# A change to a kernel

A Trainium2 kernel in Tile for eight cores. Each change is traced through the code before it is run; then its result is given, and at the end why.

## The inputs

From the reference program:

~~~python
D_MODEL = 2048
BATCH = 1
SEQ = 256
DEPTH = 1
DA_HEADS = 8
DA_HEAD_DIM = 64
DA_V_DIM = 2 * DA_HEAD_DIM
DA_QK_WIDTH = DA_HEADS * 2 * DA_HEAD_DIM
DA_V_WIDTH = DA_HEADS * DA_V_DIM
ROPE_THETA = 500000.0
ROPE_DIM = DA_HEAD_DIM // 4
Q_BLOCK = 128
RW_HEADS = 16
RW_HEAD_DIM = 64
RW_WIDTH = RW_HEADS * RW_HEAD_DIM
DECAY_LORA = 64
AAA_LORA = 64
GATE_LORA = 160
GN_EPS = 64e-5
N_BRANCH = 2
N_EXPERTS = 16
EXPERT_FF = 1024
CAPACITY_FACTOR = 2
RMS_EPS = 1e-6
DA_COLS = 2 * DA_QK_WIDTH + DA_V_WIDTH
RW_COLS = 3 * RW_WIDTH + 2 * DECAY_LORA + 2 * AAA_LORA + GATE_LORA
GATE_COLS = N_BRANCH * D_MODEL
IN_COLS = DA_COLS + RW_COLS + GATE_COLS
RW_SPLITS = tuple(int(v) for v in np.cumsum(
    [RW_WIDTH, RW_WIDTH, RW_WIDTH, DECAY_LORA, DECAY_LORA, AAA_LORA, AAA_LORA]))
kernel_name = "hybrid_diffattn_rwkv7_ecmoe_encoder"
~~~

The reference program's inputs, by name, type and shape, before any split over the cores:

~~~text
x: bfloat16 [1, 256, 2048]
attn_norm_g: bfloat16 [1, 2048]
w_in: bfloat16 [1, 2048, 10656]
q_norm_g: bfloat16 [1, 64]
k_norm_g: bfloat16 [1, 64]
lambda_q1: bfloat16 [1, 64]
lambda_k1: bfloat16 [1, 64]
lambda_q2: bfloat16 [1, 64]
lambda_k2: bfloat16 [1, 64]
subln_g: bfloat16 [1, 128]
shift_mu: bfloat16 [1, 3488]
w0_f: bfloat16 [1, 1024]
w2_f: bfloat16 [1, 64, 1024]
w0_b: bfloat16 [1, 1024]
w2_b: bfloat16 [1, 64, 1024]
a0_f: bfloat16 [1, 1024]
a2_f: bfloat16 [1, 64, 1024]
a0_b: bfloat16 [1, 1024]
a2_b: bfloat16 [1, 64, 1024]
g2: bfloat16 [1, 160, 1024]
k_k: bfloat16 [1, 1024]
k_a: bfloat16 [1, 1024]
r_k: bfloat16 [1, 16, 64]
ln_x_w: bfloat16 [1, 1024]
ln_x_b: bfloat16 [1, 1024]
w_branch_a: bfloat16 [1, 1024, 2048]
w_branch_b: bfloat16 [1, 1024, 2048]
w_out: bfloat16 [1, 2048, 2048]
ffn_norm_g: bfloat16 [1, 2048]
w_router: bfloat16 [1, 2048, 16]
w_gate_e: bfloat16 [1, 16, 2048, 1024]
w_up_e: bfloat16 [1, 16, 2048, 1024]
w_down_e: bfloat16 [1, 16, 1024, 2048]
~~~

## The kernel

This version passes the check below. Parts that the changes do not touch are left out, as marked.

~~~python
import numpy as np
import ml_dtypes
from concourse import mybir
import concourse.bass as bass
from concourse.libnrt import PhysicalAddress, logical_to_physical_core_id, get_dma_mask_from_physical
from concourse.kernels.custom_comms.operand import DstId, remote_transfer
AF = mybir.ActivationFunctionType
OP = mybir.AluOpType
AX = ("core_a", "core_b", "hbm")
BF = mybir.dt.bfloat16
F32 = mybir.dt.float32
XA = mybir.AxisListType.X
ALL = [list(range(8))]
CDEC = float(np.exp(-0.5))
def input_shard_spec():
    col = (None, None, AX)
    vec = (None, AX)
    spec = {n: vec for n in ("w0_f", "w0_b", "a0_f", "a0_b", "k_k", "k_a", "ln_x_w", "ln_x_b")}
    spec["r_k"] = (None, AX, None)
    for n in ("w2_f", "w2_b", "a2_f", "a2_b", "g2", "w_branch_a", "w_branch_b", "w_out"):
        spec[n] = col
    spec["w_router"] = (None, AX, None)
    for n in ("w_gate_e", "w_up_e", "w_down_e"):
        spec[n] = (None, AX, None, None)
    return spec
def _consts():
# ... lines 27 to 45 left out
    iota = np.tile(np.arange(32)[None], (128, 1))
# ... lines 47 to 54 left out
def kernel(tc, ins, outs):
    nc = tc.nc
    pid = nc.sync.partition_id()
    pidg = nc.gpsimd.partition_id()
    par, parg, part, parv = pid % 2, pidg % 2, nc.tensor.partition_id() % 2, nc.vector.partition_id() % 2
    cb_np, cf_np, rep_np, e16_np = _consts()
    cb_d, cf_d, rep_d, e16_d = (nc.inline_tensor(a, name=n) for a, n in ((cb_np, "cbt"), (cf_np, "cft"), (rep_np, "rept"), (e16_np, "e16t")))
# ... lines 62 to 64 left out
    V, S, G, PE = nc.vector, nc.scalar, nc.gpsimd, nc.tensor
    ctx = []
    def pool(name, bufs, psum=False, side=None):
        kw = {} if side is None else {"side": side}
        p = tc.psum_pool(name=name, bufs=bufs) if psum else tc.sbuf_pool(name=name, bufs=bufs, reuse_waits="tile", **kw)
        ctx.append(p)
        return p.__enter__()
    def close(p):
        i = [n for n, q in enumerate(opened) if q[1] is p][0]
        ctx.remove(opened[i][0])
        opened.pop(i)[0].__exit__(None, None, None)
    opened = []
    def open_pool(*a, **k):
        p = pool(*a, **k)
        opened.append((ctx[-1], p))
        return p
# ... lines 81 to 90 left out
    def T(shape, dt=F32, name=None, p=128, at=None):
        cnt[0] += 1
        return (at or cur[0]).tile([p] + list(shape), dt, name=name or f"t{cnt[0]}")
    def TR(shape, dt, tag, bufs, p=128):
        cnt[0] += 1
        return cur[0].tile([p] + list(shape), dt, name=f"r{cnt[0]}", tag=tag, bufs=bufs)
    def BIG(shape, dt=BF):
        cnt[0] += 1
        return res.tile([128] + list(shape), dt, name=f"b{cnt[0]}", tag="big", bufs=2)
    def PS(shape, dt=F32, p=128):
        cnt[0] += 1
        return pp.tile([p] + list(shape), dt, name=f"ps{cnt[0]}", tag="ps")
    def PF(shape, dt=F32, p=128):
        cnt[0] += 1
        return pf.tile([p] + list(shape), dt, name=f"pf{cnt[0]}", tag="pf")
    def PG(shape, dt=F32, p=128):
        cnt[0] += 1
        return pg_.tile([p] + list(shape), dt, name=f"pg{cnt[0]}", tag="pg")
    def W(shape, p=None):
        cnt[0] += 1
        return (p or wp).tile([128] + list(shape), BF, name=f"w{cnt[0]}", tag="w")
    def mm(o, l, r, start=True, stop=True, **kw):
        return PE.matmul(o, l, r, start=start, stop=stop, skip_group_check=True, **kw)
    def allgather(dst, src, pat, name):
        with tc.collective(replica_groups=ALL, shared_outs=[dst], sems=1, stream=name) as cc:
            (recv,) = cc.sems
            inc = cc.remote_dma_broadcast_einops(dst, src, remote_sem=recv, repeat=pat)
            cc.wait_inc(recv, inc, acquire=[dst])
    def pair_exchange(dst, halves, name, expected_ns):
        with tc.collective(replica_groups=ALL, shared_outs=[dst], sems=1, stream=name) as cc:
            for arm in tc.SwitchCoreId([mybir.EngineType.Pool]):
                me = arm.logical % 8
                here, there = (logical_to_physical_core_id(arm.logical - me + r, arm.node_id_4, trn_type="TRN2") for r in (me, me ^ 1))
                pa = PhysicalAddress.from_phys(there)
                cc.remote_dma_fused([remote_transfer(dst_ids=[DstId(rid=pa.rid, pnc=pa.pnc)], dma_engine_mask=get_dma_mask_from_physical(here, there), remote_sem=cc.sems[0].sem, src=halves[:, (me ^ 1) % 2], dst=dst)])
            cc.wait_inc(cc.sems[0], 16, acquire=[dst], expected_ns=expected_ns)
    cb = T([512], BF, "cb")
# ... lines 128 to 130 left out
    for tt in range(2):
# ... lines 132 to 137 left out
    NV = 14
# ... lines 139 to 142 left out
    ldg(out=gn[:, 0, :], in_=ins["attn_norm_g"][0].rearrange("(p k) -> p k", k=16))
    ldg(out=vrow[12:13, 0:32], in_=mu[:, bass.ds(pidg * 32 + 3072, 32)])
    ldg(out=vrow[12:13, 32:64], in_=mu[:, bass.ds(pidg * (-32) + 3456, 32)])
    ldg(out=vrow[9:12, :], in_=mu[0, 0:3072].rearrange("(n c) -> n c", n=3)[:, bass.ds(pidg * 128, 128)])
    for n, nm in enumerate(("w0_f", "w0_b", "a0_f", "a0_b", "k_k", "k_a")):
        ldg(out=vrow[n:n + 1, :], in_=ins[nm][:, :])
# ... lines 149 to 152 left out
    todo, small = [], []
    wt = {}
    def want(key, shape, src):
        todo.append((key, shape, src))
    hist = []
    def throttle(i, cost, depth=8):
        hist.append((i, cost))
        for n in range(len(hist) - 1, -1, -1):
            depth -= hist[n][1]
            if depth < 0:
                tc.add_manual_dep(i.ins, hist[n][0].ins.name, mybir.DependencyInfo(mybir.DependencyClass.Sync, mybir.DependencyReason.DATA), reason="few loads in flight")
                break
    def after(i, j):
        tc.add_manual_dep(i.ins, j.ins.name, mybir.DependencyInfo(mybir.DependencyClass.NoSync, mybir.DependencyReason.DATA), reason="order")
    def pump(n, p=None, tiles=()):
        for i in range(min(n, len(todo))):
            key, shape, src = todo.pop(0)
            t = tiles[i].rearrange("p (a b) -> p a b", b=shape[1]) if tiles else W(shape, p)
            parts_ = 4 if shape[1] == 128 else 2
            m = shape[0] // parts_
            for h in range(parts_):
                throttle(ld(out=t[:, m * h:m * h + m, :], in_=src[:, m * h:m * h + m]), 2)
            if small and len(todo) < ntodo - 3:
                o, src = small.pop(0)
                ld(out=o, in_=src)
            wt[key] = t
    pair_w = lambda c0: wi[:, bass.ds((pid // 2) * 256 + c0, 256)].rearrange("(p k) f -> p k f", k=16)[:, bass.ds(par * 8, 8), :]
    wlo = eS.tile([128, 24, 64], BF, name="wlo", tag="wl", bufs=1)
    for n, c0 in enumerate((pid * 32 + 6144, pid * (-32) + 6528)):
        throttle(ld(out=wlo[:, 0:16, 32 * n:32 * n + 32], in_=wi[:, bass.ds(c0, 32)].rearrange("(p k) f -> p k f", k=16)), 2)
    w2s = T([8, 128], BF, "w2s", p=32, at=eS)
    g2s = T([5, 128], BF, "g2s", p=64, at=eS)
# ... lines 185 to 187 left out
    for n in (1, 0, 2):
        if n == 1:
            want(("rw", n), [16, 128], wi[:, bass.ds(pid * 128 + 3072 + 1024 * n, 128)].rearrange("(p k) f -> p k f", k=16))
        else:
            want(("rw", n), [8, 256], pair_w(3072 + 1024 * n))
    for n in range(3):
        want(("da", n), [8, 256], pair_w(1024 * n))
    for n in range(2):
        src = wi[:, bass.ds(pid * 256 + 6560 + 2048 * n, 256)].rearrange("(p k) f -> p k f", k=16)
        for half in range(2):
            want(("g", 2 * n + half), [8, 256], src[:, 8 * half:8 * half + 8, :])
    for n, nm in enumerate(("w_branch_a", "w_branch_b")):
        want(("br", n), [8, 256], ins[nm][0].rearrange("(k p) f -> p k f", p=128))
# ... lines 201 to 210 left out
    PASS = tuple((512 * n, 512) for n in range(3)) + ((1536, 256), (1792, 256))
# ... lines 212 to 219 left out
    xsl = T([2, 256], BF, "xsl", at=eL)
    small.append((xsl[:], x[:, bass.ds(pid * 256, 256)].rearrange("(a p) f -> p a f", p=128)))
    small.append((gn[:, 1, :], ins["ffn_norm_g"][0].rearrange("(p k) -> p k", k=16)))
    wr = T([2, 16], BF, "wr", at=eL)
    small.append((wr[:], ins["w_router"][0].rearrange("(j p) e -> p j e", p=128)))
    frow = T([128], BF, "frow", p=2)
    small.append((frow[:], ins["ffn_norm_g"][0, bass.ds(pid * 256, 256)].rearrange("(j p) -> j p", p=128)))
    rep = T([8, 128], BF, "rep", p=16)
    small.append((rep[:], rep_d[:, :].rearrange("p (a b) -> p a b", b=128)))
    esel = T([2, 16], BF, "esel")
    small.append((esel[:], e16_d[bass.ds(pid * 2, 2), :].flatten().rearrange("(o f) -> o f", o=1).to_broadcast([128, 32])))
    ntodo = len(todo)
    pump(3)
# ... lines 233 to 241 left out
    ZF = [T([4, 128], BF, f"ZF{d}", at=eL) for d in range(2)]
# ... lines 243 to 255 left out
    for tt in range(2):
        for kh in range(2):
# ... lines 258 to 261 left out
            nv = (8, 4, 8, 4)[2 * tt + kh]
            vcp = V.tensor_tensor(out=o[:, 0:nv], in0=ps[:, 0:nv], in1=ngf[:, 0, 8 * kh:8 * kh + nv, None].to_broadcast([128, nv, 128]), op=OP.mult)
            for k in range(nv, 8):
                S.activation(out=o[:, k], in_=ps[:, k], func=AF.Copy, scale=ngf[:, 0, 8 * kh + k:8 * kh + k + 1])
    junk = TR([3072], BF, "jk", 1)[:, 0:2048]
    jsq = S.activation(out=junk, in_=xs[:, 0, :], func=AF.Square, accum_out=ss[:, 0:1])
# ... lines 268 to 270 left out
    V.tensor_tensor(out=ss[:, 1:2], in0=ss[:, 1:2], in1=ss[:, 2:3], op=OP.add)
    def lnrsqrt(dst, src, scale, behind=None):
        V.tensor_scalar(out=dst, in0=src, scalar1=scale, scalar2=1e-6, op0=OP.mult, op1=OP.add)
        after(S.activation(out=dst, in_=dst, func=AF.Ln), behind or lnx)
        return S.activation(out=dst, in_=dst, func=AF.Exp, scale=-0.5)
    rstd = T([2], F32, "rstd", at=res)
    sg0 = S.preload_act_table_set("sigmoid_and_others")
    after(sg0, lnrsqrt(rstd[:], ss[:, 0:2], 1.0 / 2048, ln0))
    rbp = PF([2, 128])
    for tt in range(2):
        mm(rbp[:, tt, :], rstd[:, tt:tt + 1].to_broadcast([128, 128]), identf)
    rstdB = T([256], F32, "rstdB", at=res)
    V.tensor_copy(out=rstdB[:], in_=rbp[:].rearrange("p a b -> p (a b)"))
    vps = PF([NV], BF)
    PE.transpose(vps[:], vrow[:], ident[0:NV, 0:NV])
    vc = T([NV], F32, "vc", at=res)
# ... lines 287 to 297 left out
    def mix(width, n, dst, a, b, op, behind=None):
# ... lines 299 to 303 left out
        u = TR([256], F32, "u", 2, p=width)
        ua = S.activation(out=u[:], in_=pad[:, 1:257], func=AF.Copy, scale=om)
        if behind is not None:
            after(ua, behind)
        sh = TR([256], F32, "sh", 2, p=width)
        V.tensor_tensor(out=sh[:], in0=pad[:, 0:256], in1=pad[:, 2:258], op=OP.add)
        return V.scalar_tensor_tensor(out=dst, in0=sh[:], scalar=hm, in1=u[:], op0=OP.mult, op1=OP.add)
    lom = T([256], BF, "lom", p=64)
    lops = PS([256], p=64)
    for k in range(16):
        mm(lops[:], wlo[:, k, :], xT[:, k, :], k == 0, k == 15)
    loe = mix(64, 12, lom[:], lops[:], rstdB[0:64, :], OP.mult)
    lall = xs[0:64, 0, :].rearrange("p (r t) -> p r t", r=8)
    allgather(lall, lom[:], "R p f -> S p R f", "lo")
    xTf = xT[:].rearrange("p k t -> p (k t)")
    rwp = {n: TR([2, 256], F32, "x2", 8)[:] for n in (0, 2)}
    rwr = xs[:, 1, 0:1536].bitcast(F32)
    pr, pk, pv = T([256], F32, "pr"), T([256], F32, "pk"), T([256], F32, "pv")
    def partial(n, behind=None):
        ps = PS([2, 256])
        for h in range(2):
            for k in range(8):
                i = mm(ps[:, h, :], wt["rw", n][:, k, 128 * h:128 * h + 128], xTf[:, bass.ds(part * 2048 + 256 * k, 256)], k == 0, k == 7)
                if behind is not None:
                    after(i, behind)
        if n == 0:
            after(V.tensor_tensor(out=rwp[n], in0=ps[:], in1=rstdB[:, None, :].to_broadcast([128, 2, 256]), op=OP.mult), loe)
        else:
            S.activation(out=rwp[n], in_=ps[:], func=AF.Copy)
        pair_exchange(rwr[:, 256 * n:256 * n + 256], rwp[n], f"rw{n}", 3000)
        return i
    def joined(n, dst, behind=None):
        return mix(128, 9 + n, dst[:], rwr[:, 256 * n:256 * n + 256], rwp[n].rearrange("p a t -> p (a t)")[:, bass.ds(parv * 256, 256)], OP.add, behind)
    kps = PS([256])
    for k in range(16):
        mm(kps[:], wt["rw", 1][:, k, :], xT[:, k, :], k == 0, k == 15)
    mix(128, 10, pk[:], kps[:], rstdB[:], OP.mult)
    partial(0)
    mrv, mrn = T([2, 2, 128], BF, "mrv", at=eL), T([2, 2, 128], BF, "mrn", at=eL)
    G.tensor_copy(out=mrv[:, 1, 0], in_=below)
    G.tensor_tensor(out=mrv[:, 1, 1], in0=below, in1=ident, op=OP.add)
    G.tensor_scalar(out=mrv[:, 0, 1], in0=below, scalar1=-1.0, scalar2=1.0, op0=OP.mult, op1=OP.add)
    G.tensor_tensor(out=mrv[:, 0, 0], in0=mrv[:, 0, 1], in1=ident, op=OP.subtract)
    G.tensor_scalar(out=mrn[:], in0=mrv[:], scalar1=-1.0, scalar2=None, op0=OP.mult)
    pump(3)
    b2 = lambda t: t[:, None, :].to_broadcast([128, 2, 256])
    c2 = lambda t: t.rearrange("p (c t) -> p c t", c=2)
    twd = TR([6, 256], BF, "wl", 1, p=32)
    for d in range(2):
        after(S.activation(out=twd[:, 2 * d:2 * d + 2], in_=lall[0:32, 2 * d:2 * d + 2, :], func=AF.Tanh), sg0)
    gds = T([5, 256], BF, "gds", p=64)
    S.activation(out=gds[32:64], in_=lall[32:64, 0:5, :], func=AF.Sigmoid)
    wap = [PS([2, 256]) for d in range(2)]
    for d in range(2):
        for i in range(2):
            mm(wap[d][:, 1, :], w2s[:, 4 + 2 * d + i, :], lall[0:32, 4 + 2 * d + i, :], i == 0, i == 1)
    for d in range(2):
        for i in range(2):
            mm(wap[d][:, 0, :], w2s[:, 2 * d + i, :], twd[:, 2 * d + i, :], i == 0, i == 1)
    X2 = lambda: TR([2, 256], F32, "x2", 8)
    sw, ag = X2(), X2()
    for d in range(2):
        S.activation(out=sw[:, d, :], in_=wap[d][:, 0, :], func=AF.Sigmoid, bias=vc[:, W0 + d:W0 + d + 1])
    for d in range(2):
        sga = S.activation(out=ag[:, d, :], in_=wap[d][:, 1, :], func=AF.Sigmoid, bias=vc[:, A0 + d:A0 + d + 1])
    lnx = S.preload_act_table_set("natural_log_exp_and_others")
    after(lnx, sga)
    ksq = TR([256], BF, "hs", 1)
    S.activation(out=ksq[:], in_=pk[:], func=AF.Square, scale=ck_k)
    nps = PS([256])
    pvm = partial(2, mm(nps[:], blkb, ksq[:]))
    rn = T([256], F32, "rn")
    rnm = V.tensor_scalar(out=rn[:], in0=nps[:], scalar1=1e-24, scalar2=None, op0=OP.max)
    after(S.activation(out=rn[:], in_=rn[:], func=AF.Ln), lnx)
    rne = S.activation(out=rn[:], in_=rn[:], func=AF.Exp, scale=-0.5)
    kkp = T([256], F32, "kkp")
    joined(0, pr, rne)
    Ls = T([2, 257], F32, "Ls")
    G.memset(Ls[:, :, 0:1], 0.0)
    for d in range(2):
        after(V.tensor_tensor_scan(out=Ls[:, d, 1:257], data0=onesb[:], data1=sw[:, d, :], initial=0.0, op0=OP.mult, op1=OP.add), rnm)
    fs = T([2], F32, "fs", at=eL)
    V.tensor_tensor(out=fs[:], in0=Ls[:, :, 192], in1=Ls[:, :, 64], op=OP.subtract)
    q1, q3 = X2(), X2()
    mid = lambda d: Ls[:, d, 64:193:128][:, :, None].to_broadcast([128, 2, 128])
    inc = lambda d: c2(Ls[:, d, 1:257])
    exc = lambda d: c2(Ls[:, d, 0:256])
    V.tensor_tensor(out=c2(q3[:, 0]), in0=inc(0), in1=mid(0), op=OP.subtract)
    V.tensor_tensor(out=c2(q3[:, 1]), in0=mid(1), in1=exc(1), op=OP.subtract)
    V.tensor_tensor(out=c2(q1[:, 0]), in0=mid(0), in1=exc(0), op=OP.subtract)
    V.tensor_tensor(out=c2(q1[:, 1]), in0=inc(1), in1=mid(1), op=OP.subtract)
    e1, e2, e3 = X2(), X2(), X2()
    for dst, src, sg in ((e2, q3, -1), (e3, q3, 1), (e1, q1, 1)):
        after(S.activation(out=dst[:], in_=src[:], func=AF.Exp, scale=sg * CDEC), lnx)
    fse = S.activation(out=fs[:], in_=fs[:], func=AF.Exp, scale=-CDEC)
    after(fse, lnx)
    joined(2, pv, fse)
    dap, dar = TR([2, 2, 3, 128], F32, "jk", 1), TR([2, 3, 128], F32, "wl", 1)
    for tt in range(2):
        for n0, n1 in ((0, 2), (2, 3)):
            ps = PF([n1 - n0, 2, 128])
            for n in range(n0, n1):
                for k in range(8):
                    dmm = mm(ps[:, n - n0].rearrange("p a b -> p (a b)"), xTf[:, bass.ds(part * 2048 + 256 * k + 128 * tt, 128)], wt["da", n][:, k, :], k == 0, k == 7)
                    after(dmm, pvm)
            after(S.activation(out=dap[:, :, tt, n0:n1, :].rearrange("p h n c -> p n h c"), in_=ps[:], func=AF.Copy, scale=rstd[:, tt:tt + 1]), fse)
    pair_exchange(dar[:], dap[:], "da", 4000)
    AR = T([2, 2, 2, 128], BF, "AR", at=eL)
    bt, kt = T([2, 256], BF, "bt", at=eL), T([2, 256], BF, "kt", at=eL)
    kd, tb = X2(), X2()
    for d in range(2):
        V.tensor_tensor(out=AR[:, d, :, 1, :], in0=c2(pr[:]), in1=c2(e2[:, d, :]), op=OP.mult)
        if d == 0:
            V.scalar_tensor_tensor(out=kkp[:], in0=pk[:], scalar=ck_k, in1=rn[:], op0=OP.mult, op1=OP.mult)
        V.tensor_tensor(out=tb[:, d], in0=ag[:, d], in1=kkp[:], op=OP.mult)
        V.tensor_tensor(out=bt[:, d], in0=tb[:, d], in1=e3[:, d], op=OP.mult)
        V.tensor_tensor(out=AR[:, d, :, 0, :], in0=c2(kkp[:]), in1=c2(e1[:, d, :]), op=OP.mult)
    G.tensor_scalar(out=kd[:], in0=ag[:], scalar1=ck_a, scalar2=oka[:], op0=OP.mult, op1=OP.add)
    G.tensor_tensor(out=kd[:], in0=kd[:], in1=b2(pk), op=OP.mult)
    ksum, bon = T([256], F32, "ksum"), T([256], BF, "bon")
    G.tensor_tensor(out=ksum[:], in0=kd[:, 0, :], in1=kd[:, 1, :], op=OP.add)
    G.tensor_tensor(out=ksum[:], in0=ksum[:], in1=pr[:], op=OP.mult)
    G.tensor_tensor(out=kt[:], in0=kd[:], in1=e3[:], op=OP.mult)
    S.activation(out=bon[:], in_=ksum[:], func=AF.Copy, scale=crk)
    bgp = PG([2, 256])
    mm(bgp[:, 0], blkb, bon[:])
    bv = T([256], F32, "bv", at=eL)
    S.activation(out=bv[:], in_=bgp[:, 0], func=AF.Copy)
    bvi = G.tensor_tensor(out=bv[:], in0=bv[:], in1=pv[:], op=OP.mult)
    for i in range(5):
        mm(bgp[:, 1], g2s[32:64, i, :], gds[32:64, 4 - i, :], i == 0, i == 4)
    gg = T([256], F32, "gg", at=eL)
    S.activation(out=gg[:], in_=bgp[:, 1], func=AF.Copy)
    cur[0] = eL
    qk = TR([2, 4, 64], F32, "a2", 4)
    va = T([2, 128], BF, "va")
    dao = dap[:].rearrange("p a t n c -> p (a t n c)")[:, bass.ds(parg * 768, 768)].rearrange("p (t n c) -> p t n c", t=2, n=3)
    after(G.tensor_tensor(out=qk[:].rearrange("p t (n a) c -> p t n (a c)", n=2), in0=dar[:, :, 0:2, :], in1=dao[:, :, 0:2, :], op=OP.add), bvi)
    after(G.tensor_tensor(out=va[:], in0=dar[:, :, 2, :], in1=dao[:, :, 2, :], op=OP.add), bvi)
    pump(3)
    cur[0] = eS
    graw = res.tile([128, 2, 2, 256], BF, name="graw")
    gstate = {"n": 0}
    def gates(m, behind=None):
        for i in range(gstate["n"], min(gstate["n"] + m, 64)):
            n, j, k = i // 32, i // 16 % 2, i % 16
            if k == 0:
                gstate["ps"] = PG([256])
            w = mm(gstate["ps"][:], wt["g", 2 * n + k // 8][:, k % 8, 128 * j:128 * j + 128], xT[:, k, :], k == 0, k == 15)
            if behind is not None:
                after(w, behind)
            if k == 15:
                S.activation(out=graw[:, n, j, :], in_=gstate["ps"][:], func=AF.Copy)
                G.tensor_tensor(out=graw[:, n, j, :], in0=graw[:, n, j, :], in1=rstdB[:], op=OP.mult)
        gstate["n"] = min(gstate["n"] + m, 64)
    m0t = cm[:, 0:256].rearrange("p (d t) -> p d t", d=2)
    mlv = cm[:, 256:1024].rearrange("p (l d t) -> p l d t", l=6, d=2)
    ATb, ATk, M, MT, ZT = {}, {}, {}, {}, {}
    def amat(src, d, h):
        r = slice(64 * h, 64 * h + 64)
        ps = PS([2, 2, 128])
        for g in range(2):
            c = d ^ g
            mm(ps[:, g], src[r, d, 128 * c:128 * c + 128], AR[r, d, c, :, :])
        return ps
    for d in range(2):
        MT[d], M[d] = T([4, 128], BF, f"MT{d}", at=eL), T([4, 128], BF, f"M{d}", at=eL)
        aps = [amat(bt, d, h) for h in range(2)]
        gates((4, 2)[d])
        for h in range(2):
            ATb[d, h] = T([2, 2, 128], BF, at=eL)
            V.tensor_tensor(out=ATb[d, h][:, :, 0, :], in0=aps[h][:, :, 0, :], in1=mrn[:, d, 0, None, :].to_broadcast([128, 2, 128]), op=OP.mult)
            o = MT[d][:, 2 * h:2 * h + 2, :]
            V.tensor_tensor(out=o, in0=ATb[d, h][:, :, 0, :], in1=m0t[:, d, None, :].to_broadcast([128, 2, 128]), op=OP.mult)
            V.tensor_tensor(out=o, in0=o, in1=ident[:, None, :].to_broadcast([128, 2, 128]), op=OP.add)
        for h in range(2):
            S.activation(out=ATb[d, h][:, :, 1, :], in_=aps[h][:, :, 1, :], func=AF.Copy)
        ps = PS([4, 128], BF)
        for n in range(4):
            pt_ = PE.transpose(ps[:, n, :], MT[d][:, n, :], ident)
        gates(4, pt_)
        S.activation(out=M[d][:], in_=ps[:], func=AF.Copy)
    cur[0] = eL
    qsq = TR([8, 64], F32, "a2", 4)
    qk8 = qk[:].rearrange("p a b c -> p (a b) c")
    qsi = G.tensor_tensor(out=qsq[:], in0=qk8, in1=qk8, op=OP.mult)
    bcp = PF([384])
    mm(bcp[:], onesb[0:1, 0:128], brow[:].rearrange("p a b -> p (a b)"))
    S.activation(out=bcv[:].rearrange("p a b -> p (a b)"), in_=bcp[:], func=AF.Copy)
    lam = T([4], F32, "lam")
    lpr = T([2, 64], F32, "lpr")
    V.tensor_tensor(out=lpr[:], in0=bcv[:, 2:6, :].rearrange("p (a b) c -> p a b c", b=2)[:, :, 0, :], in1=bcv[:, 2:6, :].rearrange("p (a b) c -> p a b c", b=2)[:, :, 1, :], op=OP.mult)
    V.tensor_reduce(out=lam[:, 0:2], in_=lpr[:], axis=XA, op=OP.add)
    after(S.activation(out=lam[:, 0:2], in_=lam[:, 0:2], func=AF.Exp), lnx)
    V.tensor_tensor(out=lam[:, 2:3], in0=lam[:, 1:2], in1=lam[:, 0:1], op=OP.subtract)
    V.tensor_scalar(out=lam[:, 3:4], in0=lam[:, 2:3], scalar1=-0.2, scalar2=None, op0=OP.add)
    cur[0] = eS
    def keys(d, behind):
        for h in range(2):
            ATk[d, h] = T([2, 2, 128], BF, at=eL)
            S.activation(out=ATk[d, h][:], in_=amat(kt, d, h)[:], func=AF.Copy)
            after(G.tensor_tensor(out=ATk[d, h][:], in0=ATk[d, h][:], in1=mrv[:, d, None, :, :].to_broadcast([128, 2, 2, 128]), op=OP.mult), behind)
    for d in range(2):
        for h in range(2):
            G.tensor_tensor(out=ATb[d, h][:, :, 1, :], in0=ATb[d, h][:, :, 1, :], in1=mrn[:, d, 1, None, :].to_broadcast([128, 2, 128]), op=OP.mult)
    pvb = TR([256], BF, "hs", 1)
    S.activation(out=pvb[:], in_=pv[:], func=AF.Copy)
    vtp = PF([2, 128], BF)
    for c in range(2):
        PE.transpose(vtp[:, c, :], pvb[:, 128 * c:128 * c + 128], ident)
    vt = T([2, 128], BF, "vt", at=eL)
    S.activation(out=vt[:], in_=vtp[:], func=AF.Copy)
    bkp = PF([2, 2, 128], BF)
    for d in range(2):
        PE.transpose(bkp[:, d, 0, :], bt[:, d, 128 * d:128 * d + 128], ident)
        PE.transpose(bkp[:, d, 1, :], kt[:, d, 128 * d:128 * d + 128], ident)
    bktok = T([2, 2, 128], BF, "bktok", at=eL)
    S.activation(out=bktok[:, :, 0, :], in_=bkp[:, :, 0, :], func=AF.Copy, scale=-1.0)
    S.activation(out=bktok[:, :, 1, :], in_=bkp[:, :, 1, :], func=AF.Copy)
    cur[0] = eL
    es = [TR([2, 256], F32, "a2", 4) for n in range(2)]
    nmx, sm = T([2, 2], F32, "nmx"), T([2, 2], F32, "sm")
    sps = {}
    qn = T([2, 4, 64], BF, "qn")
    def normalise(va_, ta):
        qss = T([8], F32, "qss")
        after(V.tensor_reduce(out=qss[:], in_=qsq[:], axis=XA, op=OP.add), va_)
        qrs = T([8], F32, "qrs")
        V.tensor_scalar(out=qrs[:], in0=qss[:], scalar1=1.0 / 64, scalar2=1e-6, op0=OP.mult, op1=OP.add)
        after(S.activation(out=qrs[:], in_=qrs[:], func=AF.Ln), ta)
        S.activation(out=qrs[:], in_=qrs[:], func=AF.Exp, scale=-0.5)
        G.tensor_tensor(out=qk8, in0=qk8, in1=qrs[:, :, None].to_broadcast([128, 8, 64]), op=OP.mult)
        xr = T([2, 4, 16], F32, "xr")
        for tt in range(2):
            b4 = lambda t: t.rearrange("p (a b) c -> p a b c", a=2)
            G.tensor_tensor(out=b4(qn[:, tt]), in0=b4(qk[:, tt]), in1=bcv[:, 0:2, None, :].to_broadcast([128, 2, 2, 64]), op=OP.mult)
            G.tensor_tensor(out=b4(xr[:, tt]), in0=b4(qk[:, tt, :, 0:16]), in1=bcv[:, 0:2, None, 0:16].to_broadcast([128, 2, 2, 16]), op=OP.mult)
        cosb = cs[:, :, None, 0:8].to_broadcast([128, 2, 4, 8])
        sinb = cs[:, :, None, 8:16].to_broadcast([128, 2, 4, 8])
        x1, x2 = xr[:, :, :, 0:8], xr[:, :, :, 8:16]
        ra, rb, rc, rd = (T([2, 4, 8], F32) for _ in range(4))
        G.tensor_tensor(out=ra[:], in0=x1, in1=cosb, op=OP.mult)
        G.tensor_tensor(out=rb[:], in0=x2, in1=sinb, op=OP.mult)
        G.tensor_tensor(out=rc[:], in0=x2, in1=cosb, op=OP.mult)
        G.tensor_tensor(out=rd[:], in0=x1, in1=sinb, op=OP.mult)
        G.tensor_tensor(out=qn[:, :, :, 0:8], in0=ra[:], in1=rb[:], op=OP.subtract)
        G.tensor_tensor(out=qn[:, :, :, 8:16], in0=rc[:], in1=rd[:], op=OP.add)
    def queries(behind, ta):
        qtp = PF([2, 2, 128], BF)
        for tt in range(2):
            for n in range(2):
                after(PE.transpose(qtp[:, n, tt, :], qn[:, tt, 2 * n:2 * n + 2, :].rearrange("p a b -> p (a b)"), ident), behind)
        after(S.activation(out=qT[:], func=AF.Copy, in_=qtp[:].rearrange("p a b c -> p a (b c)")), ta)
    def scores(n, behind):
        r = slice(64 * n, 64 * n + 64)
        sps[n] = sp = PF([2, 256])
        for tt in range(2):
            after(mm(sp[:, tt, :], qT[r, 0, 128 * tt:128 * tt + 128], qT[r, 1, :]), behind)
        V.tensor_reduce(out=nmx[:, n, :], in_=sp[:], axis=XA, op=OP.max)
        V.tensor_scalar(out=nmx[:, n, :], in0=nmx[:, n, :], scalar1=-0.125, scalar2=None, op0=OP.mult)
    def expo(n, behind):
        for tt in range(2):
            after(S.activation(out=es[n][:, tt, :], in_=sps[n][:, tt, :], func=AF.Exp, bias=nmx[:, n, tt:tt + 1], scale=0.125, accum_out=sm[:, n, tt:tt + 1]), behind)
    qT = T([2, 256], BF, "qT")
    def halves(t, l, k):
        return t.rearrange("p n (q two b) -> p n q two b", two=2, b=1 << l)[:, :, :, k, :]
    p4 = lambda t, l: t.rearrange("p n (q b) -> p n q b", b=1 << l)
    def sums(l, d):
        ZT[l, d] = ZF[d] if l == 6 else TR([4, 64], BF, f"z{d}", 2)
        zp = PS([4, 64])
        mh = halves(M[d][:], l, d)
        for n in range(4):
            i = mm(zp[:, n, :], ATb[d, n // 2][:, n % 2, 0, :], mh[:, n])
        zh = halves(ZT[l, d][:], l, d) if l == 6 else p4(ZT[l, d][:], l)
        V.tensor_tensor(out=zh, in0=p4(zp[:], l), in1=p4(mlv[:, l - 1, d, None, :].to_broadcast([128, 4, 64]), l), op=OP.mult)
        return i
    def join(l, d):
        mh = halves(M[d][:], l, d)
        mp = PS([4, 64])
        for n in range(4):
            i = mm(mp[:, n, :], MT[d][:, n, :], ZT[l, d][:, n, :])
        return i, V.tensor_tensor(out=mh, in0=p4(mp[:], l), in1=mh, op=OP.add)
    def flip(l, d):
        th = halves(MT[d][:], l, 1 - d)
        tp = PS([4, 64])
        ih = halves(ident[:, None, :], l, 1 - d)
        for n in range(4):
            if l < 6:
                i = mm(tp[:, n, :], M[d][:, n, :], ih[:, 0])
            else:
                mm(tp[:, n, :], ZT[l, d][:, n, :], th[:, n], True, False)
                i = mm(tp[:, n, :], ident, th[:, n], False, True)
        return i, S.activation(out=th, in_=p4(tp[:], l), func=AF.Copy)
    for d in range(2):
        zi = sums(1, d)
    keys(0, qsi)
    for l in range(1, 7):
        if l < 6:
            for d in range(2):
                mi, ma = join(l, d)
                gates((1, 3)[d], mi)
        for d in range(2):
            if l < 6:
                sums(l + 1, d)
            ti, tc_ = flip(l, d)
            gates(1, ti)
        if l == 1:
            keys(1, qsi)
# ... lines 612 to 618 left out
    U = {}
    Sst = None
    yps = PS([256])
    def outputs(g):
        for h in range(2):
            r = slice(64 * h, 64 * h + 64)
            for c in range(2):
                o = yps[r, 128 * c:128 * c + 128]
                if g == 0:
                    for d in range(2):
                        mm(o, vt[:, c, r], ATk[d, h][:, d ^ c, 1, :], d == 0 and c == 0, False)
                    mm(o, U[0][:, h, c, :], ATb[c, h][:, 0, 1, :], False, False)
                else:
                    d = 1 - c
                    mm(o, Sst[r, d, :], AR[r, d, c, 1, :], False, False)
                    mm(o, U[1][:, h, d, :], ATb[d, h][:, 1, 1, :], False, True)
    for g in range(2):
        wps = [PS([2, 64]) for h in range(2)]
        wsb = T([2, 2, 64], BF)
        for h in range(2):
            r = slice(64 * h, 64 * h + 64)
            for d in range(2):
                mm(wps[h][:, d, :], ATk[d, h][:, g, 0, :], vt[:, d ^ g, r], True, g == 0)
                if g == 1:
                    mm(wps[h][:, d, :], AR[r, d, d ^ g, 0, :], Sst[r, d, :], False, True)
            if h == 1:
                gates(2)
            wc = V.tensor_copy(out=wsb[:, h], in_=wps[h][:])
        ups = PS([2, 2, 64])
        for h in range(2):
            for d in range(2):
                ui = mm(ups[:, h, d, :], MT[d][:, 2 * h + g, :], wsb[:, h, d, :])
        gates(2, ui)
        u = T([2, 2, 64], BF)
        V.tensor_copy(out=u[:], in_=ups[:])
        U[g] = u
        if g == 0:
# ... lines 656 to 662 left out
            Sst = T([2, 64], BF, "Sst")
            sti = V.tensor_tensor(out=Sst[:], in0=sp[:], in1=fs[:, :, None].to_broadcast([128, 2, 64]), op=OP.mult)
        if g == 0:
            outputs(0)
# ... lines 667 to 671 left out
    y, ybf = T([256], F32, "y"), T([256], BF, "ybf")
    S.activation(out=ybf[:], in_=yps[:], func=AF.Copy)
    V.tensor_copy(out=y[:], in_=yps[:])
    mps = PS([256])
    mi_ = mm(mps[:], blkm, ybf[:])
    gates(3, mi_)
    yc, ysq, sd = T([256], F32, "yc"), T([256], BF, "ysq"), T([256], F32, "sd")
    V.tensor_tensor(out=yc[:], in0=y[:], in1=mps[:], op=OP.subtract)
    S.activation(out=ysq[:], in_=yc[:], func=AF.Square)
    vps2 = PS([256])
    vi_ = mm(vps2[:], blkm, ysq[:])
    gates(3, vi_)
    pump(4)
    after(S.activation(out=sd[:], in_=vps2[:], func=AF.Ln, bias=eps_gn[:]), lnx)
    sde = S.activation(out=sd[:], in_=sd[:], func=AF.Exp, scale=-0.5)
    V.tensor_tensor(out=yc[:], in0=yc[:], in1=sd[:], op=OP.mult)
    V.tensor_scalar(out=yc[:], in0=yc[:], scalar1=clnw, scalar2=clnb, op0=OP.mult, op1=OP.add)
# ... lines 689 to 693 left out
    V.reciprocal(out=sm[:], in_=sm[:])
    V.tensor_tensor(out=sm[:, 1, :], in0=sm[:, 1, :], in1=lam[:, 3:4].to_broadcast([128, 2]), op=OP.mult)
    atp = PF([2, 2, 128], BF)
    aa = T([2, 256], BF, "aa")
    for tt in range(2):
        S.activation(out=es[1][:, tt, :], in_=es[1][:, tt, :], func=AF.Copy, scale=sm[:, 1, tt:tt + 1])
        V.scalar_tensor_tensor(out=aa[:, tt, :], in0=es[0][:, tt, :], scalar=sm[:, 0, tt:tt + 1], in1=es[1][:, tt, :], op0=OP.mult, op1=OP.add)
        for kt_ in range(2):
            PE.transpose(atp[:, kt_, tt, :], aa[:, tt, 128 * kt_:128 * kt_ + 128], ident)
    aT = T([2, 2, 128], BF, "aT")
    S.activation(out=aT[:], in_=atp[:], func=AF.Copy)
    op_ = PF([2, 128])
    for tt in range(2):
        for kt_ in range(2):
            mm(op_[:, tt, :], aT[:, kt_, tt, :], va[:, kt_, :], kt_ == 0, kt_ == 1)
    oa = T([2, 128], F32, "oa")
    V.tensor_copy(out=oa[:], in_=op_[:])
    osq = T([2, 128], F32, "osq")
    oss = T([2], F32, "oss")
    for tt in range(2):
        S.activation(out=osq[:, tt, :], in_=op_[:, tt, :], func=AF.Square, accum_out=oss[:, tt:tt + 1])
    ors = T([2], F32, "ors")
    ore = lnrsqrt(ors[:], oss[:], 1.0 / 128)
    on = T([2, 128], BF, "on")
    V.tensor_tensor(out=on[:], in0=oa[:], in1=ors[:, :, None].to_broadcast([128, 2, 128]), op=OP.mult)
    otp = PF([2, 128], BF)
    for tt in range(2):
        PE.transpose(otp[:, tt, :], on[:, tt, :], ident)
    ya = T([256], BF, "ya")
    sg8 = T([1], F32, "sg8")
    V.tensor_scalar(out=sg8[:], in0=vc[:, 13:14], scalar1=0.8, scalar2=None, op0=OP.mult)
    S.activation(out=ya[:], in_=otp[:].rearrange("p a b -> p (a b)"), func=AF.Copy, scale=sg8[:])
    allgather(yaall, ya[:], "R p f -> S p R f", "ya")
    gates(64)
    fps = PF([2], BF)
    PE.transpose(fps[:], frow[:], ident[0:2, 0:2])
    fcol = T([2], F32, "fcol")
    V.tensor_copy(out=fcol[:], in_=fps[:])
    wrg = T([2, 16], F32, "wrg", at=res)
    V.tensor_tensor(out=wrg[:], in0=wr[:], in1=fcol[:, :, None].to_broadcast([128, 2, 16]), op=OP.mult)
    xtp = PF([2, 256], BF)
    for tt in range(2):
        for j in range(2):
            PE.transpose(xtp[:, j, 128 * tt:128 * tt + 128], xsl[:, tt, 128 * j:128 * j + 128], ident)
    xslT = T([2, 256], BF, "xslT", at=res)
    S.activation(out=xslT[:], in_=xtp[:], func=AF.Copy)
    def warm(n, lhs, rhs, behind=None):
        keep = PG([256], p=lhs.shape[-1])
        for i in range(n):
            w = mm(keep[:], lhs, rhs)
            if behind is not None:
                after(w, behind)
# ... lines 746 to 758 left out
    m1, m2 = TR([2, 256], F32, "L2", 4), TR([2, 256], F32, "L2", 4)
    for n, src, md in ((1, yball, m2), (0, yaall, m1)):
        for j in range(2):
            ps = PS([256])
            for r_ in range(8):
                mm(ps[:], wt["br", n][:, r_, 128 * j:128 * j + 128], src[:, r_, :], r_ == 0, r_ == 7)
            V.tensor_tensor(out=md[:, j, :], in0=ps[:], in1=gt[:, n, j, :], op=OP.mult)
            if n == 0:
# ... lines 767 to 772 left out
    for j in range(2):
        ps = PS([256])
        for kk in range(16):
            mm(ps[:], wt["wo", kk // 8][:, kk % 8, 128 * j:128 * j + 128], mall[:, kk // 2, kk % 2, :], kk == 0, kk == 15)
        V.tensor_tensor(out=hT[:, j, :], in0=ps[:], in1=xslT[:, j, :], op=OP.add)
        S.activation(out=hsq[:, j, :], in_=hT[:, j, :], func=AF.Square)
    spare = BIG([2, 2048])
    pl = T([2, 17], F32, "pl")
    lps = PF([2, 17])
    for tt in range(2):
        ts = slice(128 * tt, 128 * tt + 128)
# ... lines 784 to 788 left out
    hTb, hb = TR([2, 256], BF, "L1", 3), TR([2, 256], BF, "L1", 3)
    S.activation(out=hTb[:], in_=hT[:], func=AF.Copy)
    htp = PS([2, 256], BF)
    for tt in range(2):
# ... lines 793 to 806 left out
    lgt = T([2, 16], F32, "lgt")
    V.tensor_tensor(out=lgt[:], in0=lg[:, :, 0:16], in1=rs[:, :, None].to_broadcast([128, 2, 16]), op=OP.mult)
    lmx = T([2], F32, "lmx")
    V.tensor_reduce(out=lmx[:], in_=lgt[:], axis=XA, op=OP.max)
    V.tensor_scalar(out=lmx[:], in0=lmx[:], scalar1=-1.0, scalar2=None, op0=OP.mult)
    lsm = T([2], F32, "lsm")
    for tt in range(2):
        rex = S.activation(out=lgt[:, tt, :], in_=lgt[:, tt, :], func=AF.Exp, bias=lmx[:, tt:tt + 1], accum_out=lsm[:, tt:tt + 1])
    V.reciprocal(out=lsm[:], in_=lsm[:])
    V.tensor_tensor(out=lgt[:], in0=lgt[:], in1=lsm[:, :, None].to_broadcast([128, 2, 16]), op=OP.mult)
    own4, own = T([2, 2, 16], F32, "own4"), T([2, 2], F32, "own")
    V.tensor_tensor(out=own4[:], in0=lgt[:, :, None, :].to_broadcast([128, 2, 2, 16]), in1=esel[:, None].to_broadcast([128, 2, 2, 16]), op=OP.mult)
    V.tensor_reduce(out=own[:], in_=own4[:], axis=XA, op=OP.add)
    rows = PS([2, 256])
    for e in range(2):
        for tt in range(2):
            aft = mm(rows[:, e, 128 * tt:128 * tt + 128], own[:, tt, e:e + 1].to_broadcast([128, 128]), identf)
    warm(20, xslT[:, 0, 0:128], xslT[:, 1, :], aft)
    cnt3 = T([2, 2, 3], F32, "cnt3")
    V.memset(cnt3[:], 0.0)
    for tt in range(2):
# ... lines 828 to 837 left out
    oh = T([4, 32], F32, "oh")
    V.tensor_tensor(out=oh[:], in0=iota32[:, None, :].to_broadcast([128, 4, 32]), in1=pm[:].rearrange("p a b -> p (a b)")[:, :, None].to_broadcast([128, 4, 32]), op=OP.is_equal)
    oh4 = oh[:].rearrange("p (a b) c -> p a (b c)", a=2)
    sel = T([2, 64], BF, "sel")
    V.tensor_tensor(out=sel[:], in0=oh4, in1=rs[:, :, None].to_broadcast([128, 2, 64]), op=OP.mult)
    xe = TR([16, 64], BF, "L2", 4)
    for q in range(2):
        ps = PS([8, 64])
        for kq in range(8):
            k = 8 * q + kq
            for tt in range(2):
                lhs = hall[:, tt].rearrange("p r f -> p (r f)").rearrange("t (p k) -> t k p", k=16)[:, k, :]
                mm(ps[:, kq, :], lhs, sel[:, tt, :], tt == 0, tt == 1)
        V.tensor_tensor(out=xe[:, 8 * q:8 * q + 8, :], in0=ps[:], in1=ngf[:, 1, 8 * q:8 * q + 8, None].to_broadcast([128, 8, 64]), op=OP.mult)
    pmb = T([4], BF, "pmb")
    V.tensor_scalar(out=pmb[:], in0=pm[:].rearrange("p a b -> p (a b)"), scalar1=64.0, scalar2=None, op0=OP.min)
# ... lines 854 to 856 left out
    for tt in range(2):
        V.tensor_tensor(out=goh[:, tt], in0=oh[:, None, 2 * tt:2 * tt + 2, :].to_broadcast([128, 2, 2, 32]), in1=own[:, tt, None, :, None].to_broadcast([128, 2, 2, 32]), op=OP.mult)
    gcol = T([1], F32, "gcol")
    posm = T([256], BF, "posm", p=16)
    C = T([8, 256], BF, "C")
    def combination(step, behind):
# ... lines 863 to 874 left out
        elif step < 6:
# ... lines 876 to 879 left out
            V.tensor_scalar(out=C[:, 2 * q:2 * q + 2, :], in0=pcs[:], scalar1=slotc, scalar2=None, op0=OP.is_equal)
    pg, pu = PF([512]), PF([512])
    for kk in range(8):
        for k2 in range(2):
            k = 2 * kk + k2
            for m, ps in (("g", pg), ("u", pu)):
                for fh in range(2):
                    for e in range(2):
                        j = 2 * fh + e
                        gi = mm(ps[32 * j:32 * j + 32, :], xe[:, k, 32 * e:32 * e + 32], wt[m, e, kk][:, k2, 512 * fh:512 * fh + 512], k == 0, k == 15, tile_position=(0, 32 * j))
        pump(4)
        if kk > 0:
            combination(kk - 1, gi)
    sg = TR([512], F32, "L2", 4)
    S.activation(out=sg[:], in_=pg[:], func=AF.Silu)
# ... lines 895 to 901 left out
    def down(p_, behind):
        c0, w = PASS[p_]
        m, hw = 2048 // w, w // 2
        yp = PF([hw])
        for kt_ in range(8):
            fh, c = kt_ // 4, kt_ % 4
            for dh in range(2):
                for e in range(2):
                    j = 2 * dh + e
                    i = mm(yp[32 * j:32 * j + 32, :], hdT[:, c, 64 * fh + 32 * e:64 * fh + 32 * e + 32], wt["d", p_, e, kt_ // m][:, kt_ % m, hw * dh:hw * dh + hw], kt_ == 0, kt_ == 7, tile_position=(0, 32 * j))
                    if behind is not None:
                        after(i, behind)
        pump(16 // m)
        ye = T([hw], BF, f"ye{p_}")
        S.activation(out=ye[:], in_=yp[:], func=AF.Copy, scale=gcol[:])
        yeall = W([8, hw])
        allgather(yeall[:], ye[:], "R p f -> S p R f", f"ye{p_}")
        return yeall, i
    def combine(p_, yeall, behind, halves=(0, 1)):
        c0, w = PASS[p_]
        hw = w // 2
        for tt in halves:
# ... lines 924 to 945 left out
~~~

## The check

Each version is built for the chip and then run in the instruction-level simulator with its race detector on. The run must end, and the outputs must be finite and agree with the reference within bounds. A version can fail by a data race, a semaphore race, a deadlock, NaN or inf, wrong values, a read of memory that it has not written, or a refusal by the build. The simulator fills memory that was never written with NaN and refuses most reads of bytes that still belong to an earlier tile. Tile gives a tile its slot at its first write; tiles of one tag take their slots in the order in which the code first writes them, while other ready work may be reordered; a deadlock over slots is found when the kernel is built. The race detector takes semaphore waits and drains, with what follows from them, as order. Queue order serves between TensorE's matmuls and transposes, except in the row-tile case below; on another engine it does not order a compute instruction's write after an earlier compute instruction's read, whatever the distance. It also counts as data races, when nothing orders them, two engines on one PSUM bank and 32-partition quadrant, reads included; two matmuls from different row tiles of one tiling mode into one bank and quadrant; and two Pool instructions in which different Q7 cores both read or both write the same 16 partitions, the cores being counted from each operand's start partition. A wait on an engine's compute instruction covers its earlier compute instructions. Most reads of SBUF or PSUM bytes last written under another tensor's name are refused, padding included.

## Change 1, to the kernel above

~~~diff
--- before.py
+++ after.py
@@ -399,15 +399,14 @@
     after(fse, lnx)
     joined(2, pv, fse)
     dap, dar = TR([2, 2, 3, 128], F32, "jk", 1), TR([2, 3, 128], F32, "wl", 1)
-    for tt in range(2):
-        for n0, n1 in ((0, 2), (2, 3)):
-            ps = PF([n1 - n0, 2, 128])
-            for n in range(n0, n1):
-                for k in range(8):
-                    dmm = mm(ps[:, n - n0].rearrange("p a b -> p (a b)"), xTf[:, bass.ds(part * 2048 + 256 * k + 128 * tt, 128)], wt["da", n][:, k, :], k == 0, k == 7)
-                    after(dmm, pvm)
-            after(S.activation(out=dap[:, :, tt, n0:n1, :].rearrange("p h n c -> p n h c"), in_=ps[:], func=AF.Copy, scale=rstd[:, tt:tt + 1]), fse)
-    pair_exchange(dar[:], dap[:], "da", 4000)
+    def da(tt, n0, n1, behind):
+        ps = PF([n1 - n0, 2, 128])
+        for n in range(n0, n1):
+            for k in range(8):
+                after(mm(ps[:, n - n0].rearrange("p a b -> p (a b)"), xTf[:, bass.ds(part * 2048 + 256 * k + 128 * tt, 128)], wt["da", n][:, k, :], k == 0, k == 7), behind)
+        after(S.activation(out=dap[:, :, tt, n0:n1, :].rearrange("p h n c -> p n h c"), in_=ps[:], func=AF.Copy, scale=rstd[:, tt:tt + 1]), fse)
+    da(0, 0, 2, pvm)
+    da(0, 2, 3, pvm)
     AR = T([2, 2, 2, 128], BF, "AR", at=eL)
     bt, kt = T([2, 256], BF, "bt", at=eL), T([2, 256], BF, "kt", at=eL)
     kd, tb = X2(), X2()
@@ -438,8 +437,6 @@
     qk = TR([2, 4, 64], F32, "a2", 4)
     va = T([2, 128], BF, "va")
     dao = dap[:].rearrange("p a t n c -> p (a t n c)")[:, bass.ds(parg * 768, 768)].rearrange("p (t n c) -> p t n c", t=2, n=3)
-    after(G.tensor_tensor(out=qk[:].rearrange("p t (n a) c -> p t n (a c)", n=2), in0=dar[:, :, 0:2, :], in1=dao[:, :, 0:2, :], op=OP.add), bvi)
-    after(G.tensor_tensor(out=va[:], in0=dar[:, :, 2, :], in1=dao[:, :, 2, :], op=OP.add), bvi)
     pump(3)
     cur[0] = eS
     graw = res.tile([128, 2, 2, 256], BF, name="graw")
@@ -459,17 +456,20 @@
     m0t = cm[:, 0:256].rearrange("p (d t) -> p d t", d=2)
     mlv = cm[:, 256:1024].rearrange("p (l d t) -> p l d t", l=6, d=2)
     ATb, ATk, M, MT, ZT = {}, {}, {}, {}, {}
+    ami = [None]
     def amat(src, d, h):
         r = slice(64 * h, 64 * h + 64)
         ps = PS([2, 2, 128])
         for g in range(2):
             c = d ^ g
-            mm(ps[:, g], src[r, d, 128 * c:128 * c + 128], AR[r, d, c, :, :])
+            ami[0] = mm(ps[:, g], src[r, d, 128 * c:128 * c + 128], AR[r, d, c, :, :])
         return ps
     for d in range(2):
         MT[d], M[d] = T([4, 128], BF, f"MT{d}", at=eL), T([4, 128], BF, f"M{d}", at=eL)
         aps = [amat(bt, d, h) for h in range(2)]
-        gates((4, 2)[d])
+        da(1, 2 * d, 2 + d, ami[0])
+        if d == 1:
+            pair_exchange(dar[:], dap[:], "da", 4000)
         for h in range(2):
             ATb[d, h] = T([2, 2, 128], BF, at=eL)
             V.tensor_tensor(out=ATb[d, h][:, :, 0, :], in0=aps[h][:, :, 0, :], in1=mrn[:, d, 0, None, :].to_broadcast([128, 2, 128]), op=OP.mult)
@@ -483,7 +483,12 @@
             pt_ = PE.transpose(ps[:, n, :], MT[d][:, n, :], ident)
         gates(4, pt_)
         S.activation(out=M[d][:], in_=ps[:], func=AF.Copy)
+    for d in range(2):
+        for h in range(2):
+            bvi = G.tensor_tensor(out=ATb[d, h][:, :, 1, :], in0=ATb[d, h][:, :, 1, :], in1=mrn[:, d, 1, None, :].to_broadcast([128, 2, 128]), op=OP.mult)
     cur[0] = eL
+    after(G.tensor_tensor(out=qk[:].rearrange("p t (n a) c -> p t n (a c)", n=2), in0=dar[:, :, 0:2, :], in1=dao[:, :, 0:2, :], op=OP.add), bvi)
+    after(G.tensor_tensor(out=va[:], in0=dar[:, :, 2, :], in1=dao[:, :, 2, :], op=OP.add), bvi)
     qsq = TR([8, 64], F32, "a2", 4)
     qk8 = qk[:].rearrange("p a b c -> p (a b) c")
     qsi = G.tensor_tensor(out=qsq[:], in0=qk8, in1=qk8, op=OP.mult)
@@ -503,9 +508,6 @@
             ATk[d, h] = T([2, 2, 128], BF, at=eL)
             S.activation(out=ATk[d, h][:], in_=amat(kt, d, h)[:], func=AF.Copy)
             after(G.tensor_tensor(out=ATk[d, h][:], in0=ATk[d, h][:], in1=mrv[:, d, None, :, :].to_broadcast([128, 2, 2, 128]), op=OP.mult), behind)
-    for d in range(2):
-        for h in range(2):
-            G.tensor_tensor(out=ATb[d, h][:, :, 1, :], in0=ATb[d, h][:, :, 1, :], in1=mrn[:, d, 1, None, :].to_broadcast([128, 2, 128]), op=OP.mult)
     pvb = TR([256], BF, "hs", 1)
     S.activation(out=pvb[:], in_=pv[:], func=AF.Copy)
     vtp = PF([2, 128], BF)
~~~

### Trace

1. Hunks in diff order.
 - Hunk 1: the `da` projection loop becomes a function `da(tt, n0, n1, behind)`. Only tt=0 is called here, and `pair_exchange(dar, dap, "da")` leaves. It touches tag "pf" and `dap` ("jk").
 - Hunk 2: the two Pool sums into `qk` ("a2") and `va` leave this place.
 - Hunk 3: `ami[0]` keeps the last `amat` matmul. `gates((4, 2)[d])` is replaced by `da(1, 2 * d, 2 + d, ami[0])`, and the exchange follows at d=1.
 - Hunk 4: the Pool products on `ATb[d, h][:, :, 1, :]` move up and rebind `bvi`. The `qk` and `va` sums follow them.
 - Hunk 5: the old copy of those products goes.

2. Is every element of `dap` written before the exchange? `dap` is [128, 2, 2, 3, 128], with axes h, tt, n, c. `da(0, 0, 2)` and `da(0, 2, 3)` fill tt=0 for n=0,1 and n=2. In the loop, d=0 gives `da(1, 0, 2)` and d=1 gives `da(1, 2, 3)`. All four regions are written by the time the exchange is traced at d=1. The remote transfer reads `halves[:, (me ^ 1) % 2]`, which spans both tt and all three n. The dependency covers the two earlier activations and the two later ones.

3. Are the new PSUM shapes legal? For n0=0, n1=2 the tile is [2, 2, 128] fp32, 512 words or 2 KiB, one bank. For (2, 3) it is 1 KiB. Each n writes 256 columns over k=0..7 with start at k=0 and stop at k=7. Within one bank the n=0 group ends before n=1 starts in code order. If the scheduler interleaved them, the second start would clear the first group's bits, since the Trainium skill's PSUM page says `first_mm` clears the whole bank's bits for the written quadrants. The instructions target one tile on one engine, and Tile serialises same-bank accesses within a tensor, so TensorE keeps this order. The page also says matmuls start and complete in program order.

4. Does the PF tag form a cycle? First-write order is now da(0,0,2), da(0,2,3), da(1,0,2), da(1,2,3), `bcp`, `vtp`, `bkp`. The third waits, through `after`, on `ami[0]` at d=0, the last matmul of `amat(bt, 0, 1)`. That needs `bt` and `AR`, built by VectorE from `pr`, `e1`, `e2`, `e3`, `ag`, `kkp`. None of these needs a later PF tile. The fourth waits on `ami[0]` at d=1, whose PS tiles may, at a depth that the left-out lines decide, need releases by d=0's VectorE products, activations and transpose copy. None of those reads `bcp`, `vtp` or `bkp`. `bcp` merely comes later, and its reader `bcv` serves `lam` and `normalise`.

5. Can weight slots block? `wt["da", n]` is now read as late as d=1, after the `pump(3)` that loads further tiles of tag "w". A load that wants a `da` slot must wait for those matmuls. The gate matmuls at d=0 run i=0..3 and at d=1 i=4..7, all on `wt["g", 0]`. The `da(1, ...)` matmuls need `xTf`, the already pumped `da` weights and a PF slot, and no `g` weight. So a late `g` load can delay gates but cannot be awaited by the reader that frees its slot. The pool's depth is in left-out lines; no cycle appears at any depth in which the three rw tiles and three da tiles were already placed.

6. Do fewer early gates leave `graw` incomplete? The old loop did 4+4+2+4=14 and the new does 4+4=8. The l-loop does 4 per l for l=1..5 and 2 per l for l=1..6, 32 in all. The state is then 40, against 46 before. Later calls continue from `gstate["n"]`, and `gates(64)` runs to the cap of 64. For i=16 the (n, j) pair is (0, 1) with k=0, taking a fresh PG tile, so the accumulation still spans sixteen matmuls. A key lookup in `wt` can only come later than before. `pump(4)` after the second `gates(3, vi_)` may have to wait for `g` slots, but the remaining gates need only `g` weights that come earlier in the same tag's order. That wait ends.

7. Does the moved exchange hang the Pool queue or the pair? The switch runs on Pool and needs the four `dap` activations. Pool work after it, the `ATb` products, `qk` and `va`, is not an input of any of those activations. ScalarE ahead of them has the d=0 `ATb` copies, `M[0]` and gate copies; the gate products on Pool follow their copies and feed none of this. Both cores trace the same sequence, rw0, rw2, da, so neither awaits a peer whose send sits behind its own wait. The semaphore is the collective's own, one wait of 16, unchanged.

8. Who owns `dar`'s bytes when the peer writes? `dar` shares the one "wl" buffer with `twd`, whose readers are the `wap` matmuls. The tile is still entered through `shared_outs=[dst]`, and the acquire precedes Pool's reads. No printed "wl" or "jk" tile is first written between the old place and the new one, so no later tenant is overtaken. Moving the send later only lengthens the interval after `twd`'s last read.

9. Are `qk` and `va` read before their new writes? `qk` is declared at the old place but gets its slot at the moved sum. The next line using it is `qsq`, also "a2", then two `es` tiles: four tiles on four buffers, in unchanged first-write order. `va` is first read by `op_`, far later. The output view [2, 2, 128] of `qk` matches `dar[:, :, 0:2, :]`, and `dao` spans 2·3·128=768 elements from `parg * 768`, the half the peer did not receive.

10. Do the moved Pool products break `ATb`? Slot 1 is written by the ScalarE copy inside the d/h loop, then multiplied in place, once for each of four (d, h). The removed copy was the only other multiplication, so none is doubled. Its readers, `outputs`, come later; `sums` reads slot 0. Operands are SBUF on 128 partitions from partition 0, legal on Pool, and each Q7 core keeps its own 16 partitions. The edges of the in-place `keys` products still name `qsi`, traced before them.

11. Name check: `bvi` is rebound before both `after` uses and names a Pool instruction. `dmm` no longer exists; no printed line after the diff uses it. `ami` is a list, so `amat` can set it without a scope error, and `keys` overwriting it afterwards has no reader.

12. The printed lines yield no fault. The riskiest new access is the peer's remote write into `dar` from a `dap` completed only in the loop, with `wt["da"]` held longer. It is closed by `pair_exchange` standing after `da(1, 2, 3, ...)` at d=1 and by `cc.wait_inc(..., acquire=[dst])` before Pool's sums. What remains open is slot pressure governed by left-out pool depths. The forecast is a pass.

Verdict before the run: it passes the check (chance of passing: 86 in 100).

### Result

The version passed the check.

## Why change 1 passed

A near version read memory that it had not written, or went out of bounds:

~~~text
concourse.bass_interp.WorkerFailure: Worker process crashed during simulation: 4 (exit code 1), 5 (exit code 1), 8 (exit code 1)
Worker 4 raised RuntimeError: Attempt to read data for sbuf tensor r103_1554 (id: 95) accessed memory that's potentially conflicting with
- wlo_147 (line 180, id: 11)
- r80_955 (line 96, id: 76)
(The other workers' errors are in this exception's `raised`, and on stderr.)
~~~

From that version to this one:

~~~diff
--- before.py
+++ after.py
@@ -438,6 +438,4 @@
     va = T([2, 128], BF, "va")
     dao = dap[:].rearrange("p a t n c -> p (a t n c)")[:, bass.ds(parg * 768, 768)].rearrange("p (t n c) -> p t n c", t=2, n=3)
-    after(G.tensor_tensor(out=qk[:].rearrange("p t (n a) c -> p t n (a c)", n=2), in0=dar[:, :, 0:2, :], in1=dao[:, :, 0:2, :], op=OP.add), bvi)
-    after(G.tensor_tensor(out=va[:], in0=dar[:, :, 2, :], in1=dao[:, :, 2, :], op=OP.add), bvi)
     pump(3)
     cur[0] = eS
@@ -486,5 +484,10 @@
         gates(4, pt_)
         S.activation(out=M[d][:], in_=ps[:], func=AF.Copy)
+    for d in range(2):
+        for h in range(2):
+            bvi = G.tensor_tensor(out=ATb[d, h][:, :, 1, :], in0=ATb[d, h][:, :, 1, :], in1=mrn[:, d, 1, None, :].to_broadcast([128, 2, 128]), op=OP.mult)
     cur[0] = eL
+    after(G.tensor_tensor(out=qk[:].rearrange("p t (n a) c -> p t n (a c)", n=2), in0=dar[:, :, 0:2, :], in1=dao[:, :, 0:2, :], op=OP.add), bvi)
+    after(G.tensor_tensor(out=va[:], in0=dar[:, :, 2, :], in1=dao[:, :, 2, :], op=OP.add), bvi)
     qsq = TR([8, 64], F32, "a2", 4)
     qk8 = qk[:].rearrange("p a b c -> p (a b) c")
@@ -506,7 +509,4 @@
             S.activation(out=ATk[d, h][:], in_=amat(kt, d, h)[:], func=AF.Copy)
             after(G.tensor_tensor(out=ATk[d, h][:], in0=ATk[d, h][:], in1=mrv[:, d, None, :, :].to_broadcast([128, 2, 2, 128]), op=OP.mult), behind)
-    for d in range(2):
-        for h in range(2):
-            G.tensor_tensor(out=ATb[d, h][:, :, 1, :], in0=ATb[d, h][:, :, 1, :], in1=mrn[:, d, 1, None, :].to_broadcast([128, 2, 128]), op=OP.mult)
     pvb = TR([256], BF, "hs", 1)
     S.activation(out=pvb[:], in_=pv[:], func=AF.Copy)
~~~

The riskiest place is the pair of Pool sums into `qk` and `va`, which read `dar` and `dao`. The change moves `pair_exchange(dar[:], dap[:], "da", 4000)` into the `d == 1` trip, after `da(1, 2, 3, ami[0])`. `cc.wait_inc(..., acquire=[dst])` executes nothing by itself: of this core's reads and writes of `dar`, only those that stand later in the code wait for the count. The passing version has both sums after that loop, so they acquire `dar`, and all four `da` calls have filled `dap`.

The near version left both sums at the old place, ahead of the exchange in the code. There nothing had written `dar`, and nothing made the reads wait. `dao` also lacked its tt=1 part, since only `da(0, 0, 2, pvm)` and `da(0, 2, 3, pvm)` preceded it.

The message fits: `r103_1554` met bytes of `wlo_147` and `r80_955`. `wlo` carries tag "wl" with one buffer, and `twd` and `dar` are the other printed tiles of that tag. `TR` names its tiles `r` plus a rising count, and the printed lines make 23 tiles after `twd` up to and including `dar`, which is 103 − 80. So `r80_955` is `twd` and `r103_1554` is `dar`. The deciding rule is program order of writer and reader: the check's refusal of another tile's bytes, together with the acquire rule. Hunks 1 and 2 move the reads behind the exchange. How the near version would behave on a chip was not run.

The trace in hindsight. Step 8's "the acquire precedes Pool's reads" decided it, with step 2 on the four regions of `dap` and step 12 naming the `dar` access.

Step 7 is false where it puts "gate copies" on ScalarE ahead of the last `dap` activations. `gates` copies only at `k == 15`, and the two trips of the d loop reach i=0..7, so no gate copy is traced there; the first comes in the l loop.

Step 3 gives a wrong reason where it says that Tile serialises same-bank accesses within a tensor. That holds for two different engines; two TensorE instructions get queue order only, and queue order is what keeps the n=0 group ahead of the n=1 group.

Step 5 rested on left-out pool depths, as it said. The result settles that doubt for the build, along with the PSUM-slot order of step 4. The counts 14, 8, 32, 40 and 46 in step 6 recount for the printed calls.

To carry over. When a change moves a collective later in the code, check that every read of what it delivers into its destination is also written after it, and every read of the source's late-written part after the writes of that part, because of the accesses of the destination the acquire covers only those that follow it, and a read waits only for writes that stand before it in the code.
